# A change to a kernel

A Trainium2 kernel in Tile. Each change is traced through the code before it is run; then its result is given, and at the end why.

## The inputs

From the reference program:

~~~python
D_MODEL = 1024
BATCH = 1
SEQ = 2048
DEPTH = 1
CTX_LEN = 256
GRID_W = 64
CHUNK = 64
N_DIR = 2
GLA_HEADS = 4
GLA_DK = 64
GLA_DV = 128
GLA_RANK = 16
GLA_TAU = 16.0
GLA_QK = GLA_HEADS * GLA_DK
GLA_V = GLA_HEADS * GLA_DV
GDN_HEADS = 4
GDN_DK = 128
GDN_DV = 128
GDN_QK = GDN_HEADS * GDN_DK
GDN_V = GDN_HEADS * GDN_DV
CONV_K = 3
CONV_CH = 2 * GDN_QK + GDN_V
EPS = 1e-6
SPLIT_SIZES = (GLA_QK, GLA_QK, GLA_V, GLA_V, N_DIR * GLA_RANK,
               GDN_QK, GDN_QK, GDN_V, GDN_V, N_DIR * GDN_HEADS, N_DIR * GDN_HEADS,
               2 * D_MODEL)
D_IN = sum(SPLIT_SIZES)
kernel_name = 'hybrid_gla_gdn_prefix_dit_block'
_drawn_inputs = setup_inputs
def setup_inputs(seed: int = 0) -> dict:
    key = jax.random.key(seed)
    ks = jax.random.split(key, 24)
    def nrm(k, shape, scale):
        return jax.random.normal(k, shape, jnp.float32) * scale
    dt = jnp.exp(jax.random.uniform(ks[13], (DEPTH, N_DIR, GDN_HEADS), jnp.float32, np.log(1e-3), np.log(1e-1)))
    return {
        'x': nrm(ks[0], (BATCH, SEQ, D_MODEL), 1.0),
        'c': nrm(ks[1], (BATCH, D_MODEL), 1.0),
        'ctx': nrm(ks[2], (BATCH, CTX_LEN, D_MODEL), 1.0),
        'c_ctx': nrm(ks[3], (D_MODEL,), 1.0),
        'w_mod': nrm(ks[4], (DEPTH, D_MODEL, 3 * D_MODEL), 0.5 * D_MODEL ** -0.5),
        'b_mod': nrm(ks[5], (DEPTH, 3 * D_MODEL), 0.02),
        'norm_g': 1.0 + nrm(ks[6], (DEPTH, D_MODEL), 0.05),
        'w_in': nrm(ks[7], (DEPTH, D_MODEL, D_IN), D_MODEL ** -0.5),
        'gla_up': nrm(ks[8], (DEPTH, N_DIR, GLA_RANK, GLA_QK), GLA_RANK ** -0.5),
        'gla_ub': nrm(ks[9], (DEPTH, N_DIR, GLA_QK), 0.1),
        'gla_onorm': 1.0 + nrm(ks[10], (DEPTH, GLA_DV), 0.05),
        'gdn_conv': nrm(ks[11], (DEPTH, CONV_K, CONV_K, CONV_CH), 1.0 / CONV_K),
        'gdn_a_log': jnp.log(jax.random.uniform(ks[12], (DEPTH, N_DIR, GDN_HEADS), jnp.float32, 1.0, 16.0)),
        'gdn_dt_bias': dt + jnp.log(-jnp.expm1(-dt)),
        'gdn_onorm': 1.0 + nrm(ks[14], (DEPTH, GDN_DV), 0.05),
        'w_gla_out': nrm(ks[15], (DEPTH, GLA_V, D_MODEL), GLA_V ** -0.5),
        'w_gdn_out': nrm(ks[16], (DEPTH, GDN_V, D_MODEL), GDN_V ** -0.5),
        'b_gate': nrm(ks[17], (DEPTH, 2 * D_MODEL), 0.1),
        'w_o': nrm(ks[18], (DEPTH, D_MODEL, D_MODEL), D_MODEL ** -0.5),
        'final_g': 1.0 + nrm(ks[19], (D_MODEL,), 0.05),
    }
def setup_inputs(seed=0):
    import zlib
    import numpy as np
    out = dict(_drawn_inputs(seed))
    spreads = {}
    factors = {'ctx': 8.0,
     'c_ctx': 8.0,
     'b_mod': 4.245,
     'norm_g': 4.161,
     'gla_up': 2.947,
     'gla_ub': 8.0,
     'gla_onorm': 8.0,
     'gdn_a_log': 3.315,
     'gdn_onorm': 8.0,
     'b_gate': 8.0}
    for name, (base, spread) in spreads.items():
        noise = np.random.default_rng([zlib.crc32(name.encode()), seed]).standard_normal(out[name].shape)
        drawn = base * np.exp(spread * noise) if base else spread * noise
        out[name] = __import__('jax').numpy.asarray(drawn.astype(out[name].dtype))
    for name, factor in factors.items():
        out[name] = (out[name] * factor).astype(out[name].dtype)
    return out
~~~

## The kernel

This version passes the check below. Parts that the changes do not touch are left out, as marked.

~~~python
import math
from contextlib import ExitStack
import numpy as np
import concourse.bass as bass
import concourse.tile as tile
from concourse import mybir
from concourse._compat import with_exitstack
F32 = mybir.dt.float32
F32R = mybir.dt.float32r
F16 = mybir.dt.float16
BF16 = mybir.dt.bfloat16
I32 = mybir.dt.int32
AF = mybir.ActivationFunctionType
ALU = mybir.AluOpType
AX = mybir.AxisListType
PSUM = bass.MemoryType.PSUM
DRAM = bass.MemoryType.DRAM
P = 128
D = 1024
KD = D // P
CTX = 256
SEQ = 2048
T = CTX + SEQ
NCH = T // P
NLAT = SEQ // P
NCTX = CTX // P
EPS = 1e-6
GW = 64
GH = SEQ // GW
C_AQ, C_AK, C_AV, C_AG, C_ALR = 0, 256, 512, 1024, 1536
C_BQ, C_BK, C_BV, C_BG, C_BB, C_MG = 1568, 2080, 2592, 3104, 3616, 3632
LEVELS = (64, 32, 16, 8, 4, 2, 1)
K_ID, K_LE, K_GT, K_GE, K_LT = 0, 128, 256, 384, 512
# ... lines 34 to 41 left out
def const_f32():
# ... lines 43 to 46 left out
    out[:, K_LE:K_LE + P] = s <= t
    out[:, K_GT:K_GT + P] = s > t
    out[:, K_GE:K_GE + P] = s >= t
    out[:, K_LT:K_LT + P] = s < t
    for d in range(2):
# ... lines 52 to 54 left out
        for i, m in enumerate(LEVELS):
# ... lines 56 to 62 left out
    neg = np.float32(-32768.0)
    out[:, K_NEG:K_NEG + P] = np.where(s > t, neg, 0)
    out[:, K_NEG + P:K_NEG + 2 * P] = np.where(t >= s, neg, 0)
    out[:, K_NEG + 2 * P:K_NEG + 3 * P] = np.where(s < t, neg, 0)
    out[:, K_NEG + 3 * P:K_NEG + 4 * P] = np.where(t <= s, neg, 0)
    return out
def const_i32():
    s = np.arange(P)[:, None]
    out = np.zeros((P, 2, len(MASK_LEVELS), 64), np.int32)
    for d in range(2):
        for i, m in enumerate(MASK_LEVELS):
# ... lines 74 to 76 left out
class Build:
    def __init__(self, ctx, tc, io, out, dbg=None):
        self.ctx, self.tc, self.nc, self.io, self.out = ctx, tc, tc.nc, io, out
        self.dbg = dbg or {}
    def pool(self, name, bufs=1, space=None, ctx=None):
        kw = {} if space is None else {"space": space}
        return (ctx or self.ctx).enter_context(self.tc.tile_pool(name=name, bufs=bufs, **kw))
    def consts(self):
# ... lines 85 to 87 left out
        self.kf = cp.tile([P, 5 * P], F32, name="kf")
        nc.sync.dma_start(self.kf, io["kf"][:, 0:5 * P])
        self.ident = self.kf[:, K_ID:K_ID + P]
# ... lines 91 to 97 left out
        self.eps = self.cb[:, 0:1]
        self.lnq = self.cb[:, 1:2]
    def split(self, dst_hi, dst_lo, src, hi="scalar", lo="gpsimd"):
# ... lines 101 to 105 left out
        getattr(nc, lo).tensor_tensor(dst_lo, src, dst_hi.bitcast(F32), op=ALU.subtract)
# ... lines 107 to 112 left out
        nc.vector.tensor_scalar(a, ss, scale, EPS, op0=ALU.mult, op1=ALU.add)
        nc.scalar.activation(b, a, AF.Ln)
        nc.scalar.activation(r, b, AF.Exp, scale=-0.5)
# ... lines 116 to 120 left out
    def phase_mod(self):
        nc, io = self.nc, self.io
        cp = self.cp
        rows = 8 + 8 + 24 + 8 + 16 + 2
        self.pc = cp.tile([P, 66], F32, name="pc")
# ... lines 126 to 128 left out
        with ExitStack() as ctx:
            tp = self.pool("mod", 1, ctx=ctx)
            wp = self.pool("modw", 3, ctx=ctx)
            pp = self.pool("modp", 2, PSUM, ctx=ctx)
            rt = tp.tile([rows, P], F32, name="rt")
# ... lines 134 to 140 left out
            ct = tp.tile([108, P], F32, name="ct")
# ... lines 142 to 170 left out
    def phase_h(self, hp):
        nc, io = self.nc, self.io
        self.hT = []
        with ExitStack() as ctx:
            xp = self.pool("hx", 5, ctx=ctx)
            sp = self.pool("hs", 2, ctx=ctx)
            pp = self.pool("hp", 8, PSUM, ctx=ctx)
            ss = self.cp.tile([P, NCH], F32, name="ss")
            for (c0, n, which) in self.tok_tiles():
# ... lines 180 to 184 left out
                for i in range(n):
                    c = c0 + i
                    x = xp.tile([P, D], F32, name="x")
                    src = io["ctx"][0, c * P:(c + 1) * P, :] if c < NCTX else io["x"][0, (c - NCTX) * P:(c - NCTX + 1) * P, :]
                    nc.sync.dma_start(x, src)
                    sq = sp.tile([P, D], F32, name="sq")
# ... lines 191 to 195 left out
                for kk in range(KD):
                    pt = pp.tile([P, 512], F32, name="pt")
# ... lines 198 to 200 left out
                    nc.scalar.activation(hf[:, 0:w], pt[:, 0:w], AF.Identity, bias=self.sh[:, kk, which:which + 1],
                                         scale=self.gs[:, kk, which:which + 1])
# ... lines 203 to 210 left out
        for (dst, src, n) in cols:
# ... lines 212 to 216 left out
    def proj(self, pp, w, consume, tiles=None):
# ... lines 218 to 227 left out
    def phase_proj(self, hp):
        nc, io, cp = self.nc, self.io, self.cp
        dp = self.pool("dram", 1, DRAM)
        self.d_qkv = [dp.tile([P, 3, 4, P], F32, name=f"dqkv{c}") for c in range(NCH)]
# ... lines 232 to 234 left out
        self.d_gate = dp.tile([SEQ // 256, P, 24, 256], F32, name="dgate")
        d_gate = self.d_gate
        lat = self.hT[1:]
        with ExitStack() as ctx:
            wp1 = self.pool("wsm", 1, ctx=ctx)
            sp = self.pool("sms", 3, ctx=ctx)
            pp = self.pool("smp", 4, PSUM, ctx=ctx)
# ... lines 242 to 250 left out
            def small(t0, n, ps):
                nc.scalar.copy(sm[:, t0:t0 + n], ps[:, 0:n])
                nc.vector.memset(sm[32:33, t0:t0 + n], 1.0)
                for c in range(t0 // P, (t0 + n) // P):
# ... lines 255 to 257 left out
                    pl = pq.tile([P, 512], F32, name="pq")
# ... lines 259 to 265 left out
                    gt = sp.tile([P, 512], F32, name="gt")
# ... lines 267 to 270 left out
        with ExitStack() as ctx:
            wp1 = self.pool("wav1", 1, ctx=ctx)
            sp = self.pool("avs", 3, ctx=ctx)
            pp = self.pool("avp", 4, PSUM, ctx=ctx)
# ... lines 275 to 288 left out
        with ExitStack() as ctx:
# ... lines 290 to 292 left out
            pp = self.pool("zp", 6, PSUM, ctx=ctx)
# ... lines 294 to 306 left out
            def conv_group(which, j):
# ... lines 308 to 318 left out
                def post(acc, t0, n):
                    nc.scalar.activation(acc, acc, AF.Silu)
                    for o in range(0, n, 512):
                        m = min(512, n - o)
                        a = acc[:, o:o + m]
                        if which < 2:
                            sq = sp.tile([P, 512], F32, name="sq", bufs=2)
# ... lines 326 to 331 left out
                            nc.scalar.activation(sq[:, 0:m], sq[:, 0:m], AF.Exp, scale=-0.5,
                                                 bias=self.lnq if which == 0 else 0.0)
# ... lines 334 to 337 left out
                for tap in range(3):
                    wcol = self.cw[:, (3 + tap) * 12 + ch:(3 + tap) * 12 + ch + 1]
                    src = zcx[:, tap:tap + CTX]
# ... lines 341 to 345 left out
                for hf in range(2):
                    R = GH // 2
                    acc = sp.tile([P, R, GW], F32, name="acc", bufs=2)
                    for tap in range(9):
                        dy, dx = tap // 3, tap % 3
                        wcol = self.cw[:, tap * 12 + ch:tap * 12 + ch + 1]
                        src = zpad[:, hf * R + dy:hf * R + dy + R, dx:dx + GW]
# ... lines 353 to 357 left out
            def gate_group(g):
                off = C_AG + g * P if g < 4 else (C_BG + (g - 4) * P if g < 8 else C_MG + (g - 8) * P)
                w = self.load_w(wp, [(0, off, P)], "w", P)
                def consume(t0, n, ps):
# ... lines 362 to 364 left out
                    else:
                        nc.scalar.activation(ob, ps, AF.Tanh, bias=self.pc[:, 48 + g - 8:49 + g - 8], scale=0.5)
                    b0 = (t0 - CTX) // 256
                    nc.sync.dma_start(d_gate[b0:b0 + 2, :, g, :].rearrange("b p t -> p b t"),
                                      ob.rearrange("p (b t) -> p b t", b=2))
                self.proj(pp, w, consume, lat)
# ... lines 371 to 373 left out
            gi = 0
            for which in range(3):
                for j in range(4):
                    conv_group(which, j)
                    gate_group(gi)
                    gate_group(gi + 1)
                    gi += 2
    def scalars(self, bd, sp, pq):
        nc, io, cp = self.nc, self.io, self.cp
        ad = cp.tile([P, 2, 8], F32, name="ad")
        nc.sync.dma_start(ad[:, 0, :], io["gdn_a_log"].rearrange("o d h -> o (d h)").broadcast_to([P, 8]))
        nc.sync.dma_start(ad[:, 1, :], io["gdn_dt_bias"].rearrange("o d h -> o (d h)").broadcast_to([P, 8]))
        nc.scalar.activation(ad[:, 0, :], ad[:, 0, :], AF.Exp)
        N8 = [P, NCH, 8]
        sc = lambda nm, dt=F32: cp.tile(N8, dt, name=nm)
        self.beta, self.negeg, self.ek, self.egl = sc("beta"), sc("negeg"), sc("ek"), sc("egl")
        self.negb, self.eg = sc("negb"), sc("eg")
        self.ghi, self.glo = sc("ghi", F32R), sc("glo", F32R)
        e = sp.tile(N8, F32, name="s_e", bufs=1)
        z2 = sp.tile(N8, F32, name="s_z2", bufs=1)
        z = sp.tile(N8, F32, name="s_z", bufs=1)
        r = sp.tile(N8, F32, name="s_r", bufs=1)
        x = sp.tile(N8, F32, name="s_x", bufs=1)
        bb = bd[:, :, 0:8]
        nc.scalar.activation(e, bb, AF.Exp, scale=-1.0)
        nc.vector.tensor_scalar(e, e, 1.0, 1e38, op0=ALU.add, op1=ALU.min)
        nc.vector.reciprocal(self.beta, e)
        nc.vector.tensor_scalar(self.negb, self.beta, -1.0, None, op0=ALU.mult)
        nc.vector.tensor_tensor(x, bd[:, :, 8:16], ad[:, 1, :].unsqueeze(1).broadcast_to(N8), op=ALU.add)
        nc.scalar.activation(e, x, AF.Abs)
        nc.scalar.activation(e, e, AF.Exp, scale=-1.0)
        nc.vector.tensor_scalar(r, e, 2.0, None, op0=ALU.add)
# ... lines 406 to 408 left out
        nc.vector.tensor_scalar(r, z2, 1.0 / 17, 1.0 / 15, op0=ALU.mult, op1=ALU.add)
        for q in (13, 11, 9, 7, 5, 3, 1):
            nc.vector.tensor_tensor(r, r, z2, op=ALU.mult)
            nc.vector.tensor_scalar(r, r, 1.0 / q, None, op0=ALU.add)
        nc.vector.tensor_tensor(r, r, z, op=ALU.mult)
        nc.vector.tensor_scalar(r, r, 2.0, None, op0=ALU.mult)
        nc.vector.scalar_tensor_tensor(r, x, 0.0, r, op0=ALU.max, op1=ALU.add)
        g = sp.tile(N8, F32, name="s_g", bufs=1)
        nc.vector.scalar_tensor_tensor(g, r, -1.0, ad[:, 0, :].unsqueeze(1).broadcast_to(N8), op0=ALU.mult, op1=ALU.mult)
        self.split(self.ghi, self.glo, g, hi="vector", lo="vector")
        gflat = g.rearrange("p c j -> p (c j)")
        pa = pq.tile([P, 512], F32, name="pq")
        nc.tensor.matmul(pa[:, 0:144], self.kf[:, K_LE:K_LE + P], gflat, start=True, stop=True)
        nc.tensor.matmul(pa[:, 144:288], self.kf[:, K_GE:K_GE + P], gflat, start=True, stop=True)
        nc.tensor.matmul(pa[:, 288:432], self.ones, gflat, start=True, stop=True)
        pb = pq.tile([P, 512], F32, name="pq")
        nc.tensor.matmul(pb[:, 0:144], self.kf[:, K_GT:K_GT + P], gflat, start=True, stop=True)
        nc.tensor.matmul(pb[:, 144:288], self.kf[:, K_LT:K_LT + P], gflat, start=True, stop=True)
        v = lambda ps, k: ps[:, 144 * k:144 * (k + 1)].rearrange("p (c j) -> p c j", j=8)
        for d in range(2):
            s = slice(4 * d, 4 * d + 4)
            nc.scalar.activation(self.eg[:, :, s], v(pa, d)[:, :, s], AF.Exp)
            nc.scalar.activation(self.ek[:, :, s], v(pb, d)[:, :, s], AF.Exp)
        nc.scalar.activation(self.egl, v(pa, 2), AF.Exp)
        nc.vector.tensor_scalar(self.negeg, self.eg, -1.0, None, op0=ALU.mult)
    def mixer_consts(self, mp):
# ... lines 435 to 437 left out
        self.mk = {}
        for i, m in enumerate(MASK_LEVELS):
            for d in range(2):
                self.mk[d, m] = self.ki[:, d, i, :]
        self.wt = mp.tile([P, 2, 9, P], F32R, name="wt")
        self.m01 = mp.tile([P, 4, P], F32R, name="m01")
        self.neg = mp.tile([P, 4, P], BF16, name="neg")
        self.idb = mp.tile([P, P], BF16, name="idb")
        self.id16 = mp.tile([P, 4, P], F16, name="id16")
        self.nid16 = mp.tile([P, P], F16, name="nid16")
        self.bones = mp.tile([P, 2], F32, name="bones")
        with ExitStack() as ctx:
            sp = self.pool("mcs", 1, ctx=ctx)
            w = sp.tile([P, K_N - K_W], F32, name="kw")
            nc.sync.dma_start(w, io["kf"][:, K_W:K_N])
            nc.vector.tensor_copy(self.wt.rearrange("p a b c -> p (a b c)"), w[:, 0:18 * P])
            nc.vector.tensor_copy(self.neg.rearrange("p a b -> p (a b)"), w[:, 18 * P:22 * P])
        nc.vector.tensor_copy(self.m01.rearrange("p a b -> p (a b)"), self.kf[:, P:5 * P])
        nc.vector.tensor_copy(self.idb, self.ident)
        nc.vector.tensor_copy(self.id16, self.ident.unsqueeze(1).broadcast_to([P, 4, P]))
        nc.vector.tensor_scalar(self.nid16, self.ident, -1.0, None, op0=ALU.mult)
        nc.vector.memset(self.bones, 0.0)
        nc.vector.memset(self.bones[0:64, 0:1], 1.0)
        nc.vector.memset(self.bones[64:128, 1:2], 1.0)
    def pe(self):
# ... lines 463 to 590 stand in the diff
        self.nc.vector.copy_predicated(out, mv, data)
    def blockput(self, dst, src, d, m):
        nc = self.nc
        if m == 64:
            rows = slice(0, 64) if d == 0 else slice(64, 128)
            cols = slice(64, 128) if d == 0 else slice(0, 64)
# ... lines 597 to 657 stand in the diff
        nc.sync.dma_start(g, self.d_g[c][:, d, :])
# ... lines 659 to 668 stand in the diff
                nc.tensor.matmul(ps[:, 0:384], gh[:, ct * P:(ct + 1) * P], w, start=True, stop=False)
# ... lines 670 to 692 stand in the diff
                for h in range(2):
                    rows = slice(64 * h, 64 * h + 64)
                    e = 1 if d == 0 else 0
# ... lines 696 to 701 stand in the diff
        r["dec"], r["qe"] = dec, qe
# ... lines 703 to 733 stand in the diff
            nc.tensor.matmul(ps[64 * hp:64 * hp + 64, ct * P:(ct + 1) * P], r["kt"][:, 64 * h:64 * h + 64],
                             r["v"][:, h * P:(h + 1) * P], start=True, stop=True)
        S2 = self.st.tile([P, 2, P], F32, name=f"Sa{d}")
        for ct in range(2):
            pc = ps[:, ct * P:(ct + 1) * P]
            if S is None:
# ... lines 740 to 761 stand in the diff
        t = self.op.tile([P, 4, P], F32, name="prev")
        self.nc.sync.dma_start(t.rearrange("p h t -> p (h t)"), self.d_o[i][l])
        return t
# ... lines 765 to 794 stand in the diff
            mp = self.pool("mix", 1, ctx=ctx)
            self.mixer_consts(mp)
            self.act_set("natural_log_exp_and_others")
            self.qz = [mp.tile([P, 2, 7, 2, 64], F32, name=f"qz{d}") for d in range(2)]
            self.qez = [[mp.tile([P, 2, 2, P], F32, name=f"qez{d}{i}") for i in range(2)] for d in range(2)]
            for t in self.qz + self.qez[0] + self.qez[1]:
                nc.gpsimd.memset(t, 0.0)
            dp = self.pool("dmix", 1, DRAM)
            self.d_y = dp.tile([NLAT // 2, P, 8, 256], F32, name="dy")
            self.d_o = [[dp.tile([P, 512], F32, name=f"do{i}_{l}") for l in range(NLAT)] for i in range(2)]
            self.op = self.pool("op", 2, ctx=ctx)
# ... lines 806 to 825 stand in the diff
            wp = self.pool("ow", 1, ctx=ctx)
            wab = [wp.tile([P, 8, D], F32R, name=f"wab{i}") for i in range(2)]
            wo = [wp.tile([P, 8, D], F32R, name=f"wo{i}") for i in range(2)]
            fg = wp.tile([P, D], F32, name="fgb")
            nc.sync.dma_start(fg, io["final_g"].unsqueeze(0).broadcast_to([P, D]))
            with ExitStack() as c2:
                sp = self.pool("owr", 2, ctx=c2)
                gp = self.pool("owg", 1, ctx=c2)
                pp = self.pool("owp", 2, PSUM, ctx=c2)
                scb = gp.tile([P, KD, P], F32, name="scb")
                nc.vector.tensor_copy(scb, self.sc.unsqueeze(2).broadcast_to([P, KD, P]))
                gtb = gp.tile([P, D], F32, name="gtb")
                nc.sync.dma_start(gtb, io["b_mod"][0:1, 2 * D:3 * D].broadcast_to([P, D]))
                wm = io["w_mod"].rearrange("o (k p) n -> p (o k) n", p=P)
                for q in range(4):
                    src = io["w_gla_out"] if q < 2 else io["w_gdn_out"]
                    raw = sp.tile([P, 2, D], F32, name="raw")
                    nc.sync.dma_start(raw, src[0, (q % 2) * 256:(q % 2) * 256 + 256, :].rearrange("(k p) n -> p k n", p=P))
                    self.split(wab[0][:, 2 * q:2 * q + 2], wab[1][:, 2 * q:2 * q + 2], raw)
                for g in range(2):
                    pg = pp.tile([P, 512], F32, name="pg")
                    for hh in range(2):
                        w = sp.tile([P, 4, 512], F32, name="raw")
                        nc.sync.dma_start(w, wm[:, 4 * hh:4 * hh + 4, 2 * D + g * 512:2 * D + (g + 1) * 512])
                        for kk in range(4):
                            k = 4 * hh + kk
                            nc.tensor.matmul(pg, scb[:, k, :], w[:, kk, :], start=(k == 0), stop=(k == KD - 1))
                    nc.vector.tensor_tensor(gtb[:, g * 512:(g + 1) * 512], pg, gtb[:, g * 512:(g + 1) * 512], op=ALU.add)
                for q in range(4):
                    raw = sp.tile([P, 2, D], F32, name="raw")
                    nc.sync.dma_start(raw, io["w_o"][0, q * 256:(q + 1) * 256, :].rearrange("(k p) n -> p k n", p=P))
                    nc.vector.scalar_tensor_tensor(raw, raw, 0.5, gtb.unsqueeze(1).broadcast_to([P, 2, D]), op0=ALU.mult, op1=ALU.mult)
# ... lines 858 to 860 left out
            pp = self.pool("opp", 4, PSUM, ctx=ctx)
            for b in (3, 4, 2, 5, 1, 6, 0, 7):
                y = yp.tile([P, 8, 256], F32, name="y")
                nc.sync.dma_start(y, self.d_y[b])
# ... lines 865 to 869 left out
                for j in range(8):
                    ga = sp.tile([P, 2, 256], F32, name="ga")
                    nc.sync.dma_start(ga, self.d_gate[b][:, 8 + j:24:8, :])
                    ps = pp.tile([P, 512], F32, name="pm")
# ... lines 874 to 881 left out
                    nc.vector.scalar_tensor_tensor(t, ga, 1.0, ps.rearrange("p (a t) -> p a t", a=2), op0=ALU.add, op1=ALU.mult)
                    m = sp.tile([P, 256], F32, name="mm")
                    nc.gpsimd.tensor_tensor(m, t[:, 0], t[:, 1], op=ALU.add)
                    self.split(mh[:, j], ml[:, j], m)
                for i in range(2):
                    l = 2 * b + i
                    x = sp.tile([P, D], F32, name="xo")
                    nc.sync.dma_start(x, io["x"][0, l * P:(l + 1) * P, :])
                    ss = sp.tile([P, 2], F32, name="oss")
                    for n in range(2):
                        ps = pp.tile([P, 512], F32, name="po")
# ... lines 893 to 899 left out
                        nc.vector.tensor_tensor(xs, xs, ps, op=ALU.add)
                        sq = sp.tile([P, 512], F32, name="osq")
                        nc.scalar.activation(sq, xs, AF.Square, accum_out=ss[:, n:n + 1])
                    nc.vector.tensor_tensor(ss[:, 0:1], ss[:, 0:1], ss[:, 1:2], op=ALU.add)
                    rs = self.rsqrt(sp, ss[:, 0:1], 1.0 / D, 1)
                    nc.vector.scalar_tensor_tensor(x, x, rs, fg, op0=ALU.mult, op1=ALU.mult)
                    nc.sync.dma_start(self.out[0, l * P:(l + 1) * P, :], x)
@with_exitstack
def tile_layer(ctx, tc, io, out, dbg=None, stop=99):
    b = Build(ctx, tc, io, out, dbg)
    b.consts()
    b.phase_mod()
    with ExitStack() as hctx:
        hp = b.pool("hT", 1, ctx=hctx)
        b.phase_h(hp)
        b.phase_proj(hp)
# ... lines 916 to 924 left out
def kernel(**inputs):
# ... lines 926 to 931 left out
    io = {n[3:]: nc.dram_tensor(n, a.shape, mybir.dt.from_np(a.dtype), kind="ExternalInput").ap() for n, a in arrays.items()}
# ... lines 933 to 937 left out
~~~

## The check

Each version is built for the chip and then run in the instruction-level simulator with its race detector on. The run must end, and the outputs must be finite and agree with the reference within bounds. A version can fail by a data race, a semaphore race, a deadlock, NaN or inf, wrong values, a read of memory that it has not written, or a refusal by the build. The simulator fills memory that was never written with NaN and refuses most reads of bytes that still belong to an earlier tile. Tile gives a tile its slot at its first write; tiles of one tag take their slots in the order in which the code first writes them, while other ready work may be reordered; a deadlock over slots is found when the kernel is built.

## Change 1, to the kernel above

~~~diff
--- before.py
+++ after.py
@@ -463,128 +463,19 @@
         return self.ppe.tile([P, 512], F32, name="pe")
     def pl(self):
         return self.ppl.tile([P, 512], F32, name="pl")
+    def pg(self):
+        return self.ppg.tile([P, 512], F32, name="pg")
     def pv(self):
         return self.ppv.tile([P, 512], F32, name="pv")
+    @staticmethod
+    def heads(ap):
+        return ap.rearrange("p (h t) -> p h t", h=4)
+    @staticmethod
+    def flat(ap):
+        return ap.rearrange("p h t -> p (h t)")
     def later(self, ap, d, m):
         v = ap.rearrange("p h (j e i) -> p h j e i", e=2, i=m)
         return v[:, :, :, 1 if d == 0 else 0, :]
-    def gdn_prep(self, d, c):
-        nc = self.nc
-        r = {"d": d, "c": c}
-        wk, kp = self.wk, self.kp
-        qkv = kp.tile([P, 3, 4, P], F32, name="qkv", bufs=3)
-        nc.sync.dma_start(qkv.rearrange("p a b c -> p (a b c)"), self.d_qkv[c].rearrange("p a b c -> p (a b c)"))
-        r["qT"], r["kT"] = qkv[:, 0], qkv[:, 1]
-        kq = qkv.rearrange("p a h t -> p h a t")
-        hs = slice(4 * d, 4 * d + 4)
-        m_r1 = self.kf[:, (K_LE, K_GE)[d]:(K_LE, K_GE)[d] + P]
-        m_r2 = self.kf[:, (K_GT, K_LT)[d]:(K_GT, K_LT)[d] + P]
-        l1 = self.m01[:, (1, 3)[d], :]
-        l2 = self.m01[:, (0, 2)[d], :]
-        B4 = [P, 4, P]
-        rr = []
-        for mi, m in enumerate((m_r1, m_r2)):
-            for gi, g in enumerate((self.ghi, self.glo)):
-                t = wk.tile(B4, F32R, name=f"R{mi}{gi}", bufs=1)
-                nc.gpsimd.tensor_tensor(t, g[:, c, hs].bitcast(F32).unsqueeze(2).broadcast_to(B4),
-                                        m.unsqueeze(1).broadcast_to(B4), op=ALU.mult)
-                rr.append(t)
-        dm = []
-        for mi, lm in enumerate((l1, l2)):
-            ps = self.pe()
-            pf = ps.rearrange("p (h t) -> p h t", h=4)
-            nc.tensor.matmul(ps, lm, rr[2 * mi].rearrange("p h t -> p (h t)"), start=True, stop=False)
-            nc.tensor.matmul(ps, lm, rr[2 * mi + 1].rearrange("p h t -> p (h t)"), start=False, stop=False)
-            nc.tensor.matmul(pf, self.idb, self.neg[:, 2 * d + mi].unsqueeze(1).broadcast_to(B4), start=False, stop=True)
-            t = wk.tile(B4, F32, name=f"D{mi}")
-            nc.scalar.activation(t, pf, AF.Exp)
-            dm.append(t)
-        at = kp.tile(B4, F32, name="at")
-        n32 = wk.tile(B4, F32, name="n32")
-        for hh in range(2):
-            ps = self.pe()
-            for h in (2 * hh, 2 * hh + 1):
-                o = (h % 2) * 256
-                nc.tensor.matmul(ps[:, o:o + 256], qkv[:, 1, h, :], kq[:, h, 0:2, :], start=True, stop=True)
-            pf = ps.rearrange("p (h a t) -> p h a t", h=2, a=2)
-            nc.vector.tensor_tensor(at[:, 2 * hh:2 * hh + 2], pf[:, :, 0, :], dm[0][:, 2 * hh:2 * hh + 2], op=ALU.mult)
-            for h in (2 * hh, 2 * hh + 1):
-                nc.vector.scalar_tensor_tensor(n32[:, h], pf[:, h % 2, 1, :], self.negb[:, c, 4 * d + h:4 * d + h + 1],
-                                               dm[1][:, h], op0=ALU.mult, op1=ALU.mult)
-        r["at"] = at
-        nhi = wk.tile(B4, F16, name="nhi")
-        nlo = wk.tile(B4, F16, name="nlo")
-        nc.scalar.copy(nhi, n32)
-        nc.gpsimd.tensor_tensor(nlo, n32, nhi, op=ALU.subtract)
-        pt = self.pe()
-        pk = pt.rearrange("p (h t) -> p h t", h=4)
-        for h in range(4):
-            nc.tensor.transpose(pk[:, h, :], qkv[:, 1, h, :], self.ident)
-        kt = kp.tile(B4, F32, name="kt")
-        for h in range(4):
-            nc.scalar.mul(kt[:, h], pk[:, h], self.ek[:, c, 4 * d + h:4 * d + h + 1])
-        r["kt"] = kt
-        pt = self.pe()
-        pk = pt.rearrange("p (h t) -> p h t", h=4)
-        for h in range(4):
-            nc.tensor.transpose(pk[:, h, :], qkv[:, 2, h, :], self.ident)
-        v = kp.tile(B4, F32, name="v")
-        nc.scalar.copy(v, pk)
-        r["v"] = v
-        U = wk.tile(B4, F16, name="U")
-        Tm = wk.tile(B4, F16, name="Tm")
-        nc.vector.tensor_copy(U, self.id16)
-        nc.vector.tensor_copy(Tm, self.id16)
-        e = 1 - d
-        ps = self.pl()
-        pf = ps.rearrange("p (h t) -> p h t", h=4)
-        for h in range(4):
-            nc.tensor.matmul(pf[:, h], nhi[:, h], self.id16[:, 0], start=True, stop=True)
-        self.pred(self.later(U, d, 1), self.mk[d, 1], self.later(pf, d, 1), 1)
-        self.pred(self.later(Tm, e, 1), self.mk[e, 1], self.later(nhi, e, 1), 1)
-        for m in (2, 4, 8, 16, 32, 64):
-            ps = self.pl()
-            pf = ps.rearrange("p (h t) -> p h t", h=4)
-            for h in range(4):
-                nc.tensor.matmul(pf[:, h], nhi[:, h], U[:, h], start=True, stop=True)
-            pp = wk.tile(B4, F16, name="pp")
-            nc.scalar.copy(pp, pf)
-            ps = self.pl()
-            pu = ps[:, 0:256].rearrange("p (h t) -> p h t", h=4)
-            pw = ps[:, 256:512].rearrange("p (h t) -> p h t", h=4)
-            ppl, tml = self.later(pp, d, m), self.later(Tm, e, m)
-            for h in range(4):
-                nc.tensor.matmul(pu[:, h], Tm[:, h], ppl[:, h], start=True, stop=True)
-                nc.tensor.matmul(pw[:, h], pp[:, h], tml[:, h], start=True, stop=True)
-            self.blockput(U, pu, d, m)
-            self.blockput(Tm, pw, e, m)
-        Ur = U.rearrange("p h t -> p (h t)")
-        ps = self.pl()
-        pf = ps.rearrange("p (h t) -> p h t", h=4)
-        nc.tensor.matmul(ps, self.nid16, Ur, start=True, stop=False)
-        nc.tensor.matmul(ps, self.id16[:, 0], self.id16.rearrange("p h t -> p (h t)"), start=False, stop=False)
-        for h in range(4):
-            nc.tensor.matmul(pf[:, h], nhi[:, h], U[:, h], start=False, stop=False)
-            nc.tensor.matmul(pf[:, h], nlo[:, h], U[:, h], start=False, stop=(h == 3))
-        rt = wk.tile(B4, F16, name="rt")
-        nc.scalar.copy(rt, pf)
-        ps = self.pl()
-        pf = ps.rearrange("p (h t) -> p h t", h=4)
-        for h in range(4):
-            nc.tensor.matmul(pf[:, h], rt[:, h], Tm[:, h], start=True, stop=True)
-        vt = wk.tile(B4, F16, name="vt")
-        nc.scalar.copy(vt, pf)
-        ps = self.pl()
-        pf = ps.rearrange("p (h t) -> p h t", h=4)
-        nc.tensor.matmul(ps, self.id16[:, 0], Ur, start=True, stop=False)
-        for h in range(4):
-            nc.tensor.matmul(pf[:, h], Tm[:, h], rt[:, h], start=False, stop=False)
-            nc.tensor.matmul(pf[:, h], vt[:, h], rt[:, h], start=False, stop=(h == 3))
-        ub = kp.tile(B4, F32, name="ub")
-        for h in range(4):
-            nc.scalar.mul(ub[:, h], pf[:, h], self.beta[:, c, 4 * d + h:4 * d + h + 1])
-        r["ub"] = ub
-        return r
     def pred(self, out, mask, data, m):
         B = [P, 4, 64 // m, m]
         mv = mask.rearrange("p (j i) -> p j i", i=m).unsqueeze(1).broadcast_to(B)
@@ -597,61 +488,188 @@
             nc.vector.tensor_copy(dst[rows, :, cols], src[rows])
         else:
             self.pred(self.later(dst, d, m), self.mk[d, m], src.rearrange("p h (j i) -> p h j i", i=m), m)
-    def gdn_scan(self, r, S, first, need_o):
+    def gdn_prep(self, d, c, r):
+        nc = self.nc
+        r["d"], r["c"] = d, c
+        wk, kp = self.wk, self.kp
+        B4 = [P, 4, P]
+        hs = slice(4 * d, 4 * d + 4)
+        col = lambda t, h: t[:, c, 4 * d + h:4 * d + h + 1]
+        qkv = kp.tile([P, 3, 4, P], F32, name="qkv", bufs=3)
+        nc.sync.dma_start(qkv.rearrange("p a b c -> p (a b c)"), self.d_qkv[c].rearrange("p a b c -> p (a b c)"))
+        r["qT"], r["kT"] = qkv[:, 0], qkv[:, 1]
+        kq = qkv.rearrange("p a h t -> p h a t")
+        m_r = [self.kf[:, o:o + P] for o in ((K_LE, K_GE)[d], (K_GT, K_LT)[d])]
+        l_r = [self.m01[:, (1, 3)[d], :], self.m01[:, (0, 2)[d], :]]
+        at = kp.tile(B4, F32, name="at", bufs=3)
+        n32 = wk.tile(B4, F32, name="n32")
+        dm = (at, n32)
+        for mi in range(2):
+            rr = []
+            for gi, g in enumerate((self.ghi, self.glo)):
+                t = wk.tile(B4, F32R, name=f"R{gi}")
+                nc.gpsimd.tensor_tensor(t, g[:, c, hs].bitcast(F32).unsqueeze(2).broadcast_to(B4),
+                                        m_r[mi].unsqueeze(1).broadcast_to(B4), op=ALU.mult)
+                rr.append(t)
+            yield
+            ps = self.pe()
+            nc.tensor.matmul(ps, l_r[mi], self.flat(rr[0]), start=True, stop=False)
+            nc.tensor.matmul(ps, l_r[mi], self.flat(rr[1]), start=False, stop=False)
+            nc.tensor.matmul(self.heads(ps), self.idb, self.neg[:, 2 * d + mi].unsqueeze(1).broadcast_to(B4),
+                             start=False, stop=True)
+            nc.scalar.activation(self.flat(dm[mi]), ps, AF.Exp)
+            yield
+        nhi = wk.tile(B4, F16, name="nhi")
+        nlo = wk.tile(B4, F16, name="nlo")
+        for hh in range(2):
+            ps = self.pe()
+            for h in (2 * hh, 2 * hh + 1):
+                o = (h % 2) * 256
+                nc.tensor.matmul(ps[:, o:o + 256], qkv[:, 1, h, :], kq[:, h, 0:2, :], start=True, stop=True)
+            pf = ps.rearrange("p (h a t) -> p h a t", h=2, a=2)
+            h2 = slice(2 * hh, 2 * hh + 2)
+            for h in (2 * hh, 2 * hh + 1):
+                nc.vector.scalar_tensor_tensor(n32[:, h], pf[:, h % 2, 1, :], col(self.negb, h), n32[:, h],
+                                               op0=ALU.mult, op1=ALU.mult)
+            nc.vector.tensor_tensor(at[:, h2], pf[:, :, 0, :], at[:, h2], op=ALU.mult)
+            nc.scalar.copy(nhi[:, h2], n32[:, h2])
+            nc.gpsimd.tensor_tensor(nlo[:, h2], n32[:, h2], nhi[:, h2], op=ALU.subtract)
+            yield
+        r["at"] = at
+        pt = self.pe()
+        pk = self.heads(pt)
+        for h in range(4):
+            nc.tensor.transpose(pk[:, h, :], qkv[:, 1, h, :], self.ident)
+        kt = kp.tile(B4, F32, name="kt", bufs=3)
+        for h in range(4):
+            nc.scalar.mul(kt[:, h], pk[:, h], col(self.ek, h))
+        r["kt"] = kt
+        yield
+        U = wk.tile(B4, F16, name="U")
+        Tm = wk.tile(B4, F16, name="Tm")
+        nc.vector.tensor_copy(U, self.id16)
+        nc.vector.tensor_copy(Tm, self.id16)
+        e = 1 - d
+        ps = self.pl()
+        pf = self.heads(ps)
+        for h in range(4):
+            nc.tensor.matmul(pf[:, h], nhi[:, h], self.id16[:, 0], start=True, stop=True)
+        self.pred(self.later(U, d, 1), self.mk[d, 1], self.later(pf, d, 1), 1)
+        self.pred(self.later(Tm, e, 1), self.mk[e, 1], self.later(nhi, e, 1), 1)
+        yield
+        for m in (2, 4, 8, 16, 32, 64):
+            ps = self.pl()
+            for h in range(4):
+                nc.tensor.matmul(self.heads(ps)[:, h], nhi[:, h], U[:, h], start=True, stop=True)
+            pp = wk.tile(B4, F16, name="pp")
+            nc.scalar.copy(self.flat(pp), ps)
+            if m == 2:
+                pt = self.pe()
+                pk = self.heads(pt)
+                for h in range(4):
+                    nc.tensor.transpose(pk[:, h, :], qkv[:, 2, h, :], self.ident)
+                v = kp.tile(B4, F32, name="v", bufs=3)
+                nc.scalar.copy(v, pk)
+                r["v"] = v
+            yield
+            ps = self.pl()
+            pu = ps[:, 0:256].rearrange("p (h t) -> p h t", h=4)
+            pw = ps[:, 256:512].rearrange("p (h t) -> p h t", h=4)
+            ppl, tml = self.later(pp, d, m), self.later(Tm, e, m)
+            for h in range(4):
+                nc.tensor.matmul(pu[:, h], Tm[:, h], ppl[:, h], start=True, stop=True)
+                nc.tensor.matmul(pw[:, h], pp[:, h], tml[:, h], start=True, stop=True)
+            self.blockput(U, pu, d, m)
+            self.blockput(Tm, pw, e, m)
+            yield
+        ps = self.pl()
+        pf = self.heads(ps)
+        nc.tensor.matmul(ps, self.nid16, self.flat(U), start=True, stop=False)
+        nc.tensor.matmul(ps, self.id16[:, 0], self.flat(self.id16), start=False, stop=False)
+        for h in range(4):
+            nc.tensor.matmul(pf[:, h], nhi[:, h], U[:, h], start=False, stop=False)
+            nc.tensor.matmul(pf[:, h], nlo[:, h], U[:, h], start=False, stop=(h == 3))
+        rt = wk.tile(B4, F16, name="rt")
+        nc.scalar.copy(self.flat(rt), ps)
+        yield
+        ps = self.pl()
+        for h in range(4):
+            nc.tensor.matmul(self.heads(ps)[:, h], rt[:, h], Tm[:, h], start=True, stop=True)
+        vt = wk.tile(B4, F16, name="vt")
+        nc.scalar.copy(self.flat(vt), ps)
+        yield
+        ps = self.pl()
+        pf = self.heads(ps)
+        nc.tensor.matmul(ps, self.id16[:, 0], self.flat(U), start=True, stop=False)
+        for h in range(4):
+            nc.tensor.matmul(pf[:, h], Tm[:, h], rt[:, h], start=False, stop=False)
+            nc.tensor.matmul(pf[:, h], vt[:, h], rt[:, h], start=False, stop=(h == 3))
+        ub = kp.tile(B4, F32, name="ub", bufs=3)
+        for h in range(4):
+            nc.scalar.mul(ub[:, h], pf[:, h], col(self.beta, h))
+        r["ub"] = ub
+        yield
+    def gdn_scan(self, r, need_o):
         nc, wk = self.nc, self.wk
         d, c = r["d"], r["c"]
+        S = self.Sb[d]
         B4 = [P, 4, P]
         col = lambda t, h: t[:, c, 4 * d + h:4 * d + h + 1]
-        view = lambda ps: ps.rearrange("p (h t) -> p h t", h=4)
         if S is None:
             rhs = r["v"]
         else:
-            ps = view(self.pv())
+            ps = self.heads(self.pv())
             for h in range(4):
                 nc.tensor.matmul(ps[:, h], r["kT"][:, h, :], S[:, h], start=True, stop=True)
             rhs = wk.tile(B4, F32, name="rhs")
             for h in range(4):
                 nc.vector.scalar_tensor_tensor(rhs[:, h], ps[:, h], col(self.negeg, h), r["v"][:, h],
                                                op0=ALU.mult, op1=ALU.add)
-        ps = view(self.pv())
-        for h in range(4):
-            nc.tensor.matmul(ps[:, h], r["ub"][:, h], rhs[:, h], start=True, stop=True)
-        vn = wk.tile(B4, F32, name="vn")
-        nc.scalar.copy(vn, ps)
-        ps = view(self.pv())
-        for h in range(4):
-            nc.tensor.matmul(ps[:, h], r["kt"][:, h], vn[:, h], start=True, stop=True)
-        S2 = self.st.tile(B4, F32, name=f"Sb{d}")
-        for h in range(4):
-            if S is None:
-                nc.vector.tensor_copy(S2[:, h], ps[:, h])
-            else:
-                nc.vector.scalar_tensor_tensor(S2[:, h], S[:, h], col(self.egl, h), ps[:, h], op0=ALU.mult, op1=ALU.add)
+            yield
         if need_o:
             l = c - NCTX
-            po = view(self.pv())
+            prev = self.prev_o(1, l)
+            po = self.heads(self.pv())
             for h in range(4):
                 nc.tensor.matmul(po[:, h], r["qT"][:, h, :], S[:, h], start=True, stop=True)
-            oi = self.op.tile(B4, F32, name="oi")
-            prev = self.prev_o(1, l)
+            oi = self.op.tile(B4, F32, name="oi", bufs=4)
             for h in range(4):
                 if prev is None:
                     nc.scalar.mul(oi[:, h], po[:, h], col(self.eg, h))
                 else:
                     nc.vector.scalar_tensor_tensor(oi[:, h], po[:, h], col(self.eg, h), prev[:, h], op0=ALU.mult, op1=ALU.add)
-            po = view(self.pv())
+            yield
+        ps = self.heads(self.pv())
+        for h in range(4):
+            nc.tensor.matmul(ps[:, h], r["ub"][:, h], rhs[:, h], start=True, stop=True)
+        vn = wk.tile(B4, F32, name="vn")
+        nc.scalar.copy(vn, ps)
+        yield
+        ps = self.heads(self.pv())
+        for h in range(4):
+            nc.tensor.matmul(ps[:, h], r["kt"][:, h], vn[:, h], start=True, stop=True)
+        S2 = self.st.tile(B4, F32, name=f"Sb{d}")
+        for h in range(4):
+            if S is None:
+                nc.vector.tensor_copy(S2[:, h], ps[:, h])
+            else:
+                nc.vector.scalar_tensor_tensor(S2[:, h], S[:, h], col(self.egl, h), ps[:, h], op0=ALU.mult, op1=ALU.add)
+        self.Sb[d] = S2
+        yield
+        if need_o:
+            po = self.heads(self.pv())
             for h in range(4):
                 nc.tensor.matmul(po[:, h], r["at"][:, h], vn[:, h], start=True, stop=True)
             nc.vector.tensor_tensor(oi, po, oi, op=ALU.add)
-            self.put_o(1, l, oi)
-        return S2
-    def gla_prep(self, d, c):
+            yield
+            yield from self.put_o(1, l, oi)
+    def gla_prep(self, d, c, r):
         nc, wk, kp = self.nc, self.wk, self.kp
-        r = {"d": d, "c": c}
+        r["d"], r["c"] = d, c
         need_o = c >= NCTX
-        qk = kp.tile([P, 2, 2, P], F32, name="aqk", bufs=3)
+        qk = kp.tile([P, 2, 2, P], F32, name="aqk", bufs=2)
         nc.sync.dma_start(qk.rearrange("p a b t -> p (a b t)"), self.d_aqk[c].rearrange("p a b t -> p (a b t)"))
-        v = kp.tile([P, 512], F32, name="av")
+        v = kp.tile([P, 512], F32, name="av", bufs=3)
         nc.sync.dma_start(v, self.d_av[c])
         r["v"] = v
         g = wk.tile([P, 256], F32, name="g")
@@ -659,10 +677,19 @@
         gh = wk.tile([P, 256], F32R, name="gh")
         gl = wk.tile([P, 256], F32R, name="gl")
         self.split(gh, gl, g)
-        Es = []
+        yield
+        last = P - 1 if d == 0 else 0
+        dec = kp.tile([P, 2], F32, name="dec", bufs=3)
+        ke = wk.tile([P, 2, P], F32, name="ke")
+        qe = self.qez[d][c % 2]
+        ql = self.qz[d]
+        q, k = qk[:, 0], qk[:, 1]
+        kls = []
+        if need_o:
+            qkp = wk.tile([P, 2, P], F32, name="qkp")
+            nc.gpsimd.tensor_tensor(qkp, q, k, op=ALU.mult)
         for ct in range(2):
-            E = wk.tile([P, 9, P], F32, name="E", bufs=3)
-            Es.append(E)
+            E = wk.tile([P, 9, P], F32, name="E")
             for b in range(3):
                 ps = self.pe()
                 w = self.wt[:, d, 3 * b:3 * b + 3, :].rearrange("p a t -> p (a t)")
@@ -670,23 +697,12 @@
                 nc.tensor.matmul(ps[:, 0:384], gl[:, ct * P:(ct + 1) * P], w, start=False, stop=True)
                 nc.scalar.activation(E[:, 3 * b:3 * b + 3, :].rearrange("p a t -> p (a t)"), ps[:, 0:384], AF.Exp,
                                      scale=1.0 / 16)
-        last = P - 1 if d == 0 else 0
-        dec = kp.tile([P, 2], F32, name="dec")
-        ke = wk.tile([P, 2, P], F32, name="ke")
-        qe = self.qez[d][c % 2]
-        qkp = wk.tile([P, 2, P], F32, name="qkp")
-        ql = self.qz[d]
-        q, k = qk[:, 0], qk[:, 1]
-        kls = []
-        if need_o:
-            nc.gpsimd.tensor_tensor(qkp, q, k, op=ALU.mult)
-        for ct in range(2):
-            E = Es[ct]
+                yield
             nc.vector.tensor_copy(dec[:, ct:ct + 1], E[:, 0, last:last + 1])
             nc.gpsimd.tensor_tensor(ke[:, ct], E[:, 1, :], k[:, ct], op=ALU.mult)
             if not need_o:
                 continue
-            kl = wk.tile([P, 7, P], F32, name="kl", bufs=3)
+            kl = wk.tile([P, 7, P], F32, name="kl")
             kls.append(kl)
             nc.gpsimd.tensor_tensor(kl, E[:, 2:9, :], k[:, ct].unsqueeze(1).broadcast_to([P, 7, P]), op=ALU.mult)
             for i, m in enumerate(LEVELS):
@@ -696,6 +712,8 @@
                     el = E[rows, 2 + i, :].rearrange("p (j e i) -> p j e i", e=2, i=m)[:, :, e, :]
                     qq = q[rows, ct].rearrange("p (j e i) -> p j e i", e=2, i=m)[:, :, e, :]
                     nc.vector.tensor_tensor(ql[rows, ct, i, h, :].rearrange("p (j i) -> p j i", i=m), el, qq, op=ALU.mult)
+                if i == 3:
+                    yield
             for h in range(2):
                 rows = slice(64 * h, 64 * h + 64)
                 nc.gpsimd.tensor_tensor(qe[rows, ct, h, :], E[rows, 0, :], q[rows, ct], op=ALU.mult)
@@ -703,31 +721,35 @@
         pt = self.pe()
         for ct in range(2):
             nc.tensor.transpose(pt[:, ct * P:(ct + 1) * P], ke[:, ct, :], self.ident)
-        kt = kp.tile([P, 256], F32, name="akt")
+        kt = kp.tile([P, 256], F32, name="akt", bufs=3)
         nc.scalar.copy(kt, pt[:, 0:256])
         r["kt"] = kt
+        yield
         if not need_o:
-            return r
-        pd = self.pe()
+            return
+        pd = self.pg()
         for ct in range(2):
             nc.tensor.matmul(pd[:, 2 * ct:2 * ct + 2], qkp[:, ct], self.bones, start=True, stop=True)
-        at = kp.tile([P, 4, P], F32, name="aat")
+        at = kp.tile([P, 4, P], F32, name="aat", bufs=3)
         nc.vector.tensor_tensor(at, pd[:, 0:4].unsqueeze(2).broadcast_to([P, 4, P]),
                                 self.ident.unsqueeze(1).broadcast_to([P, 4, P]), op=ALU.mult)
+        yield
         for i in range(0, 7, 2):
-            ps = self.pl()
+            ps = self.pg()
             for ii in range(i, min(i + 2, 7)):
-                m = LEVELS[ii]
                 pw = ps[:, (ii - i) * 256:(ii - i) * 256 + 256]
                 for ct in range(2):
                     nc.tensor.matmul(pw[:, ct * P:(ct + 1) * P], kls[ct][:, ii, :],
                                      ql[:, ct, ii].rearrange("p h t -> p (h t)"), start=True, stop=True)
-                self.blockput(at, pw.rearrange("p (h t) -> p h t", h=4), d, m)
+            for ii in range(i, min(i + 2, 7)):
+                pw = ps[:, (ii - i) * 256:(ii - i) * 256 + 256]
+                self.blockput(at, pw.rearrange("p (h t) -> p h t", h=4), d, LEVELS[ii])
+            yield
         r["at"] = at
-        return r
-    def gla_scan(self, r, S, need_o):
+    def gla_scan(self, r, need_o):
         nc, wk = self.nc, self.wk
         d, c = r["d"], r["c"]
+        S = self.Sa[d]
         ps = self.pv()
         for h in range(4):
             ct, hp = h // 2, h % 2
@@ -740,22 +762,23 @@
                 nc.vector.tensor_copy(S2[:, ct], pc)
             else:
                 nc.vector.scalar_tensor_tensor(S2[:, ct], S[:, ct], r["dec"][:, ct:ct + 1], pc, op0=ALU.mult, op1=ALU.add)
+        self.Sa[d] = S2
+        yield
         if need_o:
             l = c - NCTX
-            po = self.pv().rearrange("p (h t) -> p h t", h=4)
+            prev = self.prev_o(0, l)
+            po = self.heads(self.pv())
             for h in range(4):
                 ct, hp = h // 2, h % 2
-                rows = slice(64 * hp, 64 * hp + 64)
                 nc.tensor.matmul(po[:, h], r["at"][:, h], r["v"][:, h * P:(h + 1) * P], start=True, stop=False)
                 nc.tensor.matmul(po[:, h], r["qe"][:, ct, hp, :], S[:, ct], start=False, stop=True)
-            prev = self.prev_o(0, l)
-            o = self.op.tile([P, 4, P], F32, name="oi")
+            o = self.op.tile([P, 4, P], F32, name="oi", bufs=4)
             if prev is None:
                 nc.scalar.copy(o, po)
             else:
                 nc.vector.tensor_tensor(o, prev, po, op=ALU.add)
-            self.put_o(0, l, o)
-        return S2
+            yield
+            yield from self.put_o(0, l, o)
     def prev_o(self, i, l):
         if l not in self.seen[i]:
             return None
@@ -765,30 +788,42 @@
     def put_o(self, i, l, o):
         if l not in self.seen[i]:
             self.seen[i][l] = True
-            self.nc.sync.dma_start(self.d_o[i][l], o.rearrange("p h t -> p (h t)"))
+            self.nc.sync.dma_start(self.d_o[i][l], self.flat(o))
         else:
-            self.finish(i, l, o)
+            yield from self.finish(i, l, o)
     def finish(self, mi, l, src):
         nc, wk = self.nc, self.wk
-        if True:
-            if "o" in self.dbg:
-                nc.sync.dma_start(self.dbg["o"][mi, l], src.rearrange("p h t -> p (h t)"))
-            sq = wk.tile([P, 4, P], F32, name="fsq", bufs=1)
-            nc.scalar.activation(sq, src, AF.Square)
-            ss = wk.tile([P, 4], F32, name="fss")
-            nc.vector.tensor_reduce(ss, sq, axis=AX.X, op=ALU.add)
-            nc.scalar.activation(ss, ss, AF.Ln, bias=self.eps, scale=1.0 / 128)
-            nc.scalar.activation(ss, ss, AF.Exp, scale=-0.5)
-            nc.gpsimd.tensor_tensor(src, src, ss.unsqueeze(2).broadcast_to([P, 4, P]), op=ALU.mult)
-            pt = self.pe()
-            for h in range(4):
-                nc.tensor.transpose(pt[:, h * P:(h + 1) * P], src[:, h], self.ident)
-            gt = wk.tile([P, 4, P], F32, name="fg", bufs=1)
-            nc.sync.dma_start(gt, self.d_gate[l // 2, :, 4 * mi:4 * mi + 4, (l % 2) * P:(l % 2) * P + P])
-            y = wk.tile([P, 4, P], F32, name="fy", bufs=1)
-            nc.vector.scalar_tensor_tensor(y.rearrange("p h t -> p (h t)"), pt, self.pc[:, 64 + mi:65 + mi],
-                                           gt.rearrange("p h t -> p (h t)"), op0=ALU.mult, op1=ALU.mult)
-            nc.sync.dma_start(self.d_y[l // 2, :, mi * 4:mi * 4 + 4, (l % 2) * P:(l % 2) * P + P], y)
+        if "o" in self.dbg:
+            nc.sync.dma_start(self.dbg["o"][mi, l], self.flat(src))
+        gt = wk.tile([P, 4, P], F32, name="fg")
+        nc.sync.dma_start(gt, self.d_gate[l // 2, :, 4 * mi:4 * mi + 4, (l % 2) * P:(l % 2) * P + P])
+        sq = wk.tile([P, 4, P], F32, name="fy")
+        nc.scalar.activation(sq, src, AF.Square)
+        ss = wk.tile([P, 4], F32, name="fss")
+        nc.vector.tensor_reduce(ss, sq, axis=AX.X, op=ALU.add)
+        nc.scalar.activation(ss, ss, AF.Ln, bias=self.eps, scale=1.0 / 128)
+        nc.scalar.activation(ss, ss, AF.Exp, scale=-0.5)
+        nc.gpsimd.tensor_tensor(src, src, ss.unsqueeze(2).broadcast_to([P, 4, P]), op=ALU.mult)
+        yield
+        yield
+        pt = self.pe()
+        for h in range(4):
+            nc.tensor.transpose(pt[:, h * P:(h + 1) * P], src[:, h], self.ident)
+        y = wk.tile([P, 4, P], F32, name="fy")
+        nc.vector.scalar_tensor_tensor(self.flat(y), pt, self.pc[:, 64 + mi:65 + mi], self.flat(gt),
+                                       op0=ALU.mult, op1=ALU.mult)
+        nc.sync.dma_start(self.d_y[l // 2, :, mi * 4:mi * 4 + 4, (l % 2) * P:(l % 2) * P + P], y)
+        yield
+    @staticmethod
+    def weave(gens):
+        live = [[0.0, 1.0 / n, i, g] for i, (g, n) in enumerate(gens)]
+        while live:
+            x = min(live, key=lambda e: (e[0] + e[1], e[2]))
+            try:
+                next(x[3])
+                x[0] += x[1]
+            except StopIteration:
+                live.remove(x)
     def phase_mix(self):
         nc = self.nc
         with ExitStack() as ctx:
@@ -806,20 +841,30 @@
             self.st = self.pool("st", 2, ctx=ctx)
             self.wk = self.pool("wk", 2, ctx=ctx)
             self.kp = self.pool("kp", 2, ctx=ctx)
-            self.ppe = self.pool("ppe", 3, PSUM, ctx=ctx)
+            self.ppe = self.pool("ppe", 2, PSUM, ctx=ctx)
             self.ppl = self.pool("ppl", 3, PSUM, ctx=ctx)
+            self.ppg = self.pool("ppg", 1, PSUM, ctx=ctx)
             self.ppv = self.pool("ppv", 2, PSUM, ctx=ctx)
             self.seen = [{}, {}]
-            Sa, Sb = [None, None], [None, None]
+            self.Sa, self.Sb = [None, None], [None, None]
             order = [(0, 1), (1, 0)] + [(2 + s, NCH - 1 - s) for s in range(NLAT)]
-            for si, pair in enumerate(order):
-                for d in range(2):
-                    c = pair[d]
-                    need = c >= NCTX
-                    a = self.gla_prep(d, c)
-                    Sa[d] = self.gla_scan(a, Sa[d], need)
-                    b = self.gdn_prep(d, c)
-                    Sb[d] = self.gdn_scan(b, Sb[d], None, need)
+            prev = None
+            for si in range(len(order) + 1):
+                gens = []
+                if prev is not None:
+                    for (a, b, need) in prev:
+                        gens.append((self.gdn_scan(b, need), 12))
+                        gens.append((self.gla_scan(a, need), 8))
+                cur = []
+                if si < len(order):
+                    for d in range(2):
+                        c = order[si][d]
+                        a, b = {}, {}
+                        gens.append((self.gdn_prep(d, c, b), 24))
+                        gens.append((self.gla_prep(d, c, a), 16))
+                        cur.append((a, b, c >= NCTX))
+                self.weave(gens)
+                prev = cur
     def phase_out(self):
         nc, io = self.nc, self.io
         with ExitStack() as ctx:
~~~

### Trace

1. Hunks, in the diff's order.
 - `pg()`, `heads`, `flat` are added: a new PSUM tag `pg`, plus view helpers. The old `gdn_prep` is removed.
 - New `gdn_prep(d, c, r)` is a generator. Tags `at`, `kt`, `v`, `ub`, `qkv` have 3 slots in `kp`; `R0`, `R1`, `n32`, `nhi`, `nlo`, `U`, `Tm`, `pp`, `rt`, `vt` have 2 in `wk`. The `D0`/`D1` tiles are gone, and `at` and `n32` receive the exponentials.
 - `gdn_scan` is a generator with state in `self.Sb`; `oi` has 4 slots.
 - `gla_prep` is a generator. `aqk` goes from 3 to 2 slots; `av`, `akt`, `aat`, `dec` go to 3; `E` and `kl` go from `bufs=3` to the pool default; score matmuls move from `pl` to `pg`.
 - `gla_scan` is a generator with state in `self.Sa`.
 - `put_o` and `finish` become generators; `fg` and `fy` use the default slots, and `fsq` is dropped.
 - `weave` is new. `phase_mix` sets `ppe` 2, `ppl` 3, `ppg` 1, `ppv` 2 and overlaps the scans of one step with the preps of the next.

2. PSUM space. Before: 3 + 3 + 2 = 8 tiles of [P, 512] F32, one 2 KiB bank each. After: 2 + 3 + 1 + 2 = 8. The Trainium skill gives 8 banks per partition, so this fits exactly.

3. SBUF growth per partition, in bytes. `kl` -3584, `E` -4608, `D0`/`D1` -8192, `fsq`/`fg`/`fy` from 6144 to 8192 (+2048), `R` unchanged at 8192, four gdn `kp` tags +8192, `av` +2048, `aqk` -2048, `akt` +1024, `aat` +2048, `oi` +4096. The sum is +1024, plus a small slot of `dec`. The total cannot be formed, since line parts are left out; the growth is small.

4. Order made by `weave`. Each generator has a step 1/n, and the smallest next progress runs, ties going to the lower index. With scans present the indices are: gdn scan d0 0, gla scan d0 1, gdn scan d1 2, gla scan d1 3, gdn prep d0 4, gla prep d0 5, gdn prep d1 6, gla prep d1 7. The two `gla_prep` generators have the same n = 16, so after k segments of d0 exactly k segments of d1 follow before segment k+1 of d0. They advance in lockstep, d0 first.

5. Can the accumulation of `dm` into `at`/`n32` read unwritten bytes? `nc.scalar.activation(self.flat(dm[mi]), ps, AF.Exp)` writes all 512 columns of `at` for mi = 0 and of `n32` for mi = 1. The following `scalar_tensor_tensor` and `tensor_tensor` read and overwrite the same elements in place. Each `n32[:, h]` is used once as decay, then holds the product that `nhi` copies. The operands are one PSUM and one SBUF tensor on VectorE, and the GpSimd subtraction `nlo` reads SBUF only. This closes.

6. Can the 3-slot gdn tags deadlock? For `at`, a step's scans still hold at(d0) and at(d1); the next step's at(d0) takes slot 3, and at(d1) waits for the old at(d0). Its last reader is `nc.tensor.matmul(po[:, h], r["at"][:, h], vn[:, h]...)` in scan d0, segment 5 of 12, later in code than the wait at segment 2 of 24. That reader needs `vn`, `pv` slots, `rhs` and the inputs of the previous step. None is a product of the current preps, and no `pe` tile stands before it. Other `oi` slots it waits on come from finishes of the previous step, whose `pe` tiles precede the current ones. Ready scan work can therefore pass the blocked exponential, and the wait ends. `qkv` ends at the scan's `qT` read by the same argument, and `kt` (written at segment 7 of 24, read at 4 of 12) likewise.

7. `E` with 2 slots. Segments 2 to 4 of each `gla_prep` write `E` for ct = 0, one per direction, taking both slots. The readers `dec`, `ke`, `kl`, `ql` and `qe` of ct = 0 all stand in code before that same direction's `E` for ct = 1, so as far as code order goes the slot comes free. It closes provided `kl` itself can be written, which the next step tests.

8. `kl` with 2 slots. The line is now `kl = wk.tile([P, 7, P], F32, name="kl")`, and `self.wk = self.pool("wk", 2, ctx=ctx)`, so 2 slots serve both directions under one tag. Is any more held at once? First step with `need_o`: `order[0]` = (0, 1) and `order[1]` = (1, 0) have c < NCTX and hit `if not need_o: continue`, so no `kl` is made. At si = 2 the pair is (2, 17), and both directions need output.
 - Segment 1 is the loads and split; 2, 3, 4 are the three `b` passes. Segment 5, up to `if i == 3: yield`, writes kl(d0, ct0). Segment 5 of d1 comes next and writes kl(d1, ct0). Both slots are taken.
 - Segment 6 ends ct = 0 and begins ct = 1 with `E`, b = 0; segments 7 and 8 are b = 1 and 2. Segment 9 of d0 writes kl(d0, ct1), a third tile. It needs kl(d0, ct0) or kl(d1, ct0) to be released.

9. Who releases them? Both tiles are kept in `kls` and read only by `nc.tensor.matmul(pw[:, ct * P:(ct + 1) * P], kls[ct][:, ii, :], ...)` in the later loop `for i in range(0, 7, 2)`. The last read of kls[0] is at ii = 6, i = 6. Could those ct = 0 matmuls run ahead by reordering, without ct = 1? For i = 0 they can write part of the single `pg` tile. The next `ps = self.pg()` (i = 2) needs that one slot back, since `ppg` has 1 buffer. Its release comes after `self.blockput(at, pw.rearrange(...), d, LEVELS[ii])` and after the ct = 1 matmuls, which read `kls[1]`. So reaching i = 6 for d0 needs kl(d0, ct1), which waits for a slot.

10. Could kl(d1, ct0) go first instead? Its last read at i = 6 of d1 likewise needs d1's earlier `pg` tiles finished, and so kl(d1, ct1). That tile is behind kl(d0, ct1) in the tag's order and also needs a slot. The cycle is closed: kl(d0, ct1) waits on the last read of kl(d0, ct0) or kl(d1, ct0), and each of those waits on a ct1 tile of `kl`. No reordering of other work gives a slot, because all readers of both held tiles are in this loop.

11. Does the older form explain the count? There `kl` had 3 slots and each `gla_prep` ran to its end before the other direction's, so at most 2 tiles were held by one call. Interleaving raises the need to 4 live tiles (2 per direction) while the slots fell to 2. The counts disagree in a real way.

12. Remaining places, briefly. `ke` and `qkp` hold one tile per direction, 2 in all. `aqk` with 2 slots is read only inside prep. `fy` is written as `sq` and later as `y`, but `sq` ends at `tensor_reduce` in its own segment. `ql` is one tile per direction, its old reads earlier in code. `qe` alternates by `c % 2`, and the scan reads the other parity. No earlier failure appears.

13. Weighing. Space and operands raise no refusal in the printed lines. The `kl` cycle at si = 2 arises on every schedule and is met when the kernel is built, before any value is computed. The forecast is a deadlock over the slots of `kl`.

Verdict before the run: it deadlocks (chance of passing: 4 in 100).

### Result

The version deadlocked.

~~~text
DeadlockException: Deadlock detected!
Tile fg_16874 (needed by I-16875, InstDMACopy from kernel.py::799) is waiting for a slot of tag 'fg' (without tag= or offset=, a tile's tag is its name) of pool 'wk' (bufs=2); all of that tag's slots are held by fg_16746, fg_16755.
Tile aqk_10202 (needed by I-10203, InstDMACopy from kernel.py::671) is waiting for a slot of tag 'aqk' (without tag= or offset=, a tile's tag is its name) of pool 'kp' (bufs=2); all of that tag's slots are held by aqk_9480, aqk_9490.
Tile av_10214 (needed by I-10215, InstDMACopy from kernel.py::673) is waiting for a slot of tag 'av' (without tag= or offset=, a tile's tag is its name) of pool 'kp' (bufs=3); all of that tag's slots are held by av_10204, av_9482, av_9492.
Tile kl_9878 (needed by I-9879, InstTensorTensor from kernel.py::707) is waiting for a slot of tag 'kl' (without tag= or offset=, a tile's tag is its name) of pool 'wk' (bufs=2); all of that tag's slots are held by kl_9690, kl_9702.
Tile g_11766 (needed by I-11767, InstDMACopy from kernel.py::676) is waiting for a slot of tag 'g' (without tag= or offset=, a tile's tag is its name) of pool 'wk' (bufs=2); all of that tag's slots are held by g_10986, g_10996.
Tile R0_10970 (needed by I-10971, InstTensorTensor from kernel.py::511) is waiting for a slot of tag 'R0' (without tag= or offset=, a tile's tag is its name) of pool 'wk' (bufs=2); all of that tag's slots are held by R0_10268, R0_10281.
Tile R1_10972 (needed by I-10973, InstTensorTensor from kernel.py::511) is waiting for a slot of tag 'R1' (without tag= or offset=, a tile's tag is its name) of pool 'wk' (bufs=2); all of that tag's slots are held by R1_10270, R1_10283.
Tile gh_10988 (needed by I-10990, InstTensorCopy from kernel.py::103) is waiting for a slot of tag 'gh' (without tag= or offset=, a tile's tag is its name) of pool 'wk' (bufs=2); all of that tag's slots are held by gh_10208, gh_10218.
[cut]
~~~

## Trying a fix

Steps 8 to 10 found it: `kl_9878` waits while `kl_9690` and `kl_9702` fill both `kl` slots. The repair must end one direction's `kl` reads before the other's first `kl` write; chaining the two `gla_prep` does so without the 7168 bytes of `bufs=4`.

~~~diff
--- before.py
+++ after.py
@@ -816,4 +816,8 @@
         yield
     @staticmethod
+    def chain(gens):
+        for g in gens:
+            yield from g
+    @staticmethod
     def weave(gens):
         live = [[0.0, 1.0 / n, i, g] for i, (g, n) in enumerate(gens)]
@@ -857,4 +861,5 @@
                         gens.append((self.gla_scan(a, need), 8))
                 cur = []
+                glas = []
                 if si < len(order):
                     for d in range(2):
@@ -862,6 +867,7 @@
                         a, b = {}, {}
                         gens.append((self.gdn_prep(d, c, b), 24))
-                        gens.append((self.gla_prep(d, c, a), 16))
+                        glas.append(self.gla_prep(d, c, a))
                         cur.append((a, b, c >= NCTX))
+                gens.append((self.chain(glas), 32))
                 self.weave(gens)
                 prev = cur
~~~

The chain writes and last reads both `kl` tiles of d0 before d1 writes one, so two slots suffice, and space is unchanged. Scans and `gdn_prep` stay woven. The remaining risk is `fg`: four finishes overlap on two slots, but the `pe` and `fy` tiles that the older ones need do not depend on the blocked loads. A pass is likely. Chance of passing: 80 in 100.

The patched version passed the check.

The pass confirms that two `kl` slots suffice once the preps are chained, and that SBUF and the `fg` overlap raise no refusal; it was not run on a chip. The patch cures the fault for the check, giving up the weaving of the two `gla_prep` generators with each other. "The repair must end" is too strong: by the code, four `kl` slots also cover the four live tiles, though whether their 7168 bytes fit is untested.

## Why change 1 failed

The rule comes from the printed text of the check: a tile gets its slot at its first write, and tiles of one tag are first written in code order. In straight code, if in code order no more tiles of a tag are live than it has slots, that tag cannot by itself cause a deadlock, though its tiles may wait behind one. Before the change, three slots and a `gla_prep` that ran to its end, holding two `kl` tiles, kept these lines safe.

On a chip. The build stops while the instructions are being ordered, so no program exists and nothing reaches a chip.

The trace in hindsight. Steps 8 to 10 decided it and hold: two slots, a third `kl` at segment 9, and no release before `ii` = 6. Step 11's four live tiles hold for the lockstep order. By the code, with three slots the cycle would still close through `pg`: the second direction's first score tile holds the slot while its ct = 1 `kl` waits for the first direction's `ii` = 6 (not run). Step 3 left the space total open; the pass shows that it fits. The patched version leaves the slot counts of `fg`, `aqk` and `R0` as they were, so those lines of the message do not contradict step 12.

To carry over. When a change interleaves generators that share a pool tag, count the tiles of that tag held across yields by all of them together. If they outnumber the slots, ask whether the last read of each needs a later tile of the same tag, or of another tag whose slots can all be held, such as `pg`.
